# A change to a kernel

A Trainium2 kernel in raw Bass. Each change is traced through the code before it is run; then its result is given, and at the end why.

## The inputs

From the reference program:

~~~python
D_MODEL = 1024
BATCH = 1
SEQ = 128
DEPTH = 2
DEC_BATCH = 1
DEC_SEQ = 128
PAST_LEN = 128
GRID_W = 64
EPS = 1e-6
MIN_GATE = 1e-30
ROPE_BASE = 10000.0
Q_BLOCK = 128
H_DA = 8
DA_QK = 32
DA_V = 64
H_RET = 4
RET_DK = 64
RET_DV = 64
RET_CHUNK = 64
H_HG = 4
HG_DK = 64
HG_DV = 64
HG_CHUNK = 16
D_DA_QK = H_DA * 2 * DA_QK
D_DA_V = H_DA * DA_V
D_RET_QK = H_RET * RET_DK
D_RET_V = H_RET * RET_DV
D_HG_K = H_HG * HG_DK
D_HG_V = H_HG * HG_DV
IN_SPLITS = (D_DA_QK, D_DA_QK, D_DA_V,
             D_RET_QK, D_RET_QK, D_RET_V, D_RET_V,
             D_HG_K, D_HG_K, D_HG_K, D_HG_V, D_HG_V)
D_IN = 2 * D_DA_QK + D_DA_V + 2 * D_RET_QK + 2 * D_RET_V + 3 * D_HG_K + 2 * D_HG_V
D_MIX = D_DA_V + D_RET_V + D_HG_V
N_EXPERTS = 16
N_GROUPS = 4
EXPERTS_PER_GROUP = 4
TOP_K = 2
D_EXPERT = 512
MASKED_SCORE = -2.0
kernel_name = "hybrid_diffusion_prefix_step"
~~~

The reference program's inputs, by name, type and shape:

~~~text
x_prompt: float32 [1, 128, 1024]
x_sample: float32 [1, 128, 1024]
cache_k: float32 [1, 2, 128, 8, 2, 32]
cache_v: float32 [1, 2, 128, 8, 64]
state_ret: float32 [1, 2, 2, 4, 64, 64]
state_hgrn: float32 [1, 2, 2, 4, 64, 64]
c: float32 [1, 1024]
c_ctx: float32 [1024]
w_in: float32 [2, 1024, 3840]
w_out: float32 [2, 1024, 1024]
w_ada: float32 [2, 1024, 6144]
b_ada: float32 [2, 6144]
norm_mix: float32 [2, 1024]
norm_ffn: float32 [2, 1024]
da_qnorm: float32 [2, 32]
da_knorm: float32 [2, 32]
da_lambda: float32 [2, 4, 32]
da_subln: float32 [2, 64]
ret_decay: float32 [2, 2, 4]
ret_norm: float32 [2, 64]
hg_lb: float32 [2, 256]
hg_norm: float32 [2, 64]
w_router: float32 [1024, 16]
router_bias: float32 [16]
w_gate: float32 [2, 16, 1024, 512]
w_up: float32 [2, 16, 1024, 512]
w_down: float32 [2, 16, 512, 1024]
~~~

## The kernel

This version passes the check below. Parts that the changes do not touch are left out, as marked.

~~~python
import math
from contextlib import ExitStack
import numpy as np
import concourse.bass as bass
from concourse import mybir
from concourse.alu_op_type import AluOpType as ALU
P = 128
D = 1024
KC = D // P
L = 2
NG = 2
D_IN = 3840
NH, DQ, DV = 8, 32, 64
HR, DR = 4, 64
NE, DE = 16, 512
KE = DE // P
SLOTS = 64
EPS = 1e-6
C_DAQ, C_DAK, C_DAV = 0, 512, 1024
C_RQ, C_RK, C_RV, C_RG = 1536, 1792, 2048, 2304
C_GQ, C_GFF, C_GFB, C_GI, C_GG = 2560, 2816, 3072, 3328, 3584
LEVELS = (64, 32, 16, 8, 4, 2, 1)
NLV = len(LEVELS)
RING = 6
KH = KC // 2
BLK = 512
N_IN = (D_IN + BLK - 1) // BLK
FAR = 1024.0
LN_LOW = 2.0 ** -60
GRID_W = 64
def host_constants():
    t = np.arange(P)
    c = {}
    c["ident"] = np.eye(P)
    masks = []
    for b in LEVELS:
        pair = (t[:, None] // (2 * b)) == (t[None, :] // (2 * b))
        fwd = pair & (t[:, None] // b % 2 == 0) & (t[None, :] // b % 2 == 1)
        masks += [fwd, fwd.T]
    c["masks"] = np.stack(masks, 1).reshape(P, -1)
    steps = []
    for b in LEVELS:
        fwd, bwd = np.zeros((P, P)), np.zeros((P, P))
        for i in t:
            base = i - i % (2 * b)
            mid, end = base + b, base + 2 * b
            if i >= mid:
                fwd[mid:i + 1, i] = 1
                bwd[mid:i, i] = 1
            else:
                fwd[i + 1:mid, i] = 1
                bwd[i:mid, i] = 1
        steps += [fwd, bwd]
    u, i = t[:, None], t[None, :]
    steps += [u <= i, u >= i]
    steps += [u > i, u < i]
    c["steps"] = np.stack(steps, 1).reshape(P, -1)
    c["dist"] = np.stack([np.maximum(i - u, 0), np.maximum(u - i, 0)], 1).reshape(P, -1)
    c["inpos"] = np.where(u < 64, i + 1, P - i) * np.ones((P, P))
    c["endpos"] = np.stack([P - 1 - t, t], 1)
    c["quarter"] = (t[:, None] // DQ == np.arange(4)[None, :])
    c["pick"] = np.stack([((u % 32 == g) | (u == NG)) * np.ones((P, P)) for g in range(NG)], 1).reshape(P, -1)
    c["pick2"] = (t[:, None] % 32 == np.arange(NG)[None, :]) | (t[:, None] == NG)
    rows = P // GRID_W
    inv = 10000.0 ** (-np.arange(DQ // 4) / (DQ // 4))
    ang = np.concatenate([np.repeat(np.arange(rows), GRID_W)[:, None] * inv, np.tile(np.arange(GRID_W), rows)[:, None] * inv], -1)
    c["cos"] = np.repeat(np.cos(ang), 2, axis=1)
    sn = np.sin(ang)
    c["sin"] = np.stack([-sn, sn], -1).reshape(P, DQ)
    c["slot"] = np.tile(np.arange(SLOTS)[None], (P, 1))
    c["rank4"] = np.tile(np.arange(4, 0, -1)[None], (P, 1))
    c["rank16"] = np.tile(np.arange(NE, 0, -1)[None], (P, 1))
    li = [0.8 - 0.6 * math.exp(-0.3 * l) for l in range(L)]
    c["lami"] = np.tile(np.array([[a, 1.0 - a] for a in li]).reshape(1, -1), (P, 1))
    return {k: np.ascontiguousarray(v, dtype=np.float32) for k, v in c.items()}
class Ledger:
    def __init__(self, known):
        self.totals, self.labels = known or ({}, {})
        self.count, self.found, self.where = {}, {}, "start"
    def made(self, sem, label=None, n=1):
        key = (sem, self.where)
        self.count[key] = self.count.get(key, 0) + n
        if label is not None:
            self.found[label] = (sem, self.where, self.count[key])
        return self.where, self.count[key]
    def value(self, sem, where, n, layer, rounds, turn):
        t = {w: self.totals.get((sem, w), 0) for w in ("start", "layer", "turn", "after")}
        if where == "start":
            return n
        v = n + t["start"]
        if t["layer"] + t["after"]:
            v = layer * (t["layer"] + t["after"]) + v
        if where != "layer":
            v = v + t["layer"]
        if t["turn"]:
            v = (turn if where == "turn" else rounds * TURNS) * t["turn"] + v
        return v
TURNS = NE // 2
class Counts:
    def __init__(self, led, sem):
        self.led, self.sem, self.l, self.rounds, self.t = led, sem, 0, 0, 0
        self.last = None
    def value(self, sem, where, n):
        return self.led.value(sem, where, n, self.l, self.rounds, self.t)
    def of(self, *label):
        if label not in self.led.labels:
            self.led.found.setdefault("missing", set()).add(label)
        return self.sem(self.led.labels.get(label, ("none",))[0])
    def at(self, *label):
        sem, where, n = self.led.labels.get(label, ("none", "start", 1))
        return self.value(sem, where, n)
    def makes(self, *label):
        self.last = (label[0], *self.led.made(label[0], label))
        return self.sem(label[0])
    def last_value(self):
        return self.value(*self.last)
    def claim(self, b):
        where, n = self.led.made(f"bank{b}_claim")
        t = self.led.totals
        for w in ("layer", "turn", "after"):
            t[(f"bank{b}_free", w)] = t.get((f"bank{b}_full", w), 0)
        return self.value(f"bank{b}_free", where, n - 1)
    def fills(self, b, *label):
        self.led.made(f"bank{b}_full", label)
        return self.sem(f"bank{b}_full")
    def freed(self, read, *label):
        sem, where, n = self.led.labels.get(read, ("bank0_full", "start", 1))
        sem = sem.replace("_full", "_free")
        if label:
            self.led.found[label] = (sem, where, n)
        self.last = (sem, where, n)
        return self.sem(sem)
    def bank(self, *read):
        return int(self.led.labels.get(read, ("bank0_full",))[0][4])
    def loads(self, s):
        where, n = self.led.made(f"slot{s}_turn")
        t = self.led.totals
        for w in ("start", "layer", "turn", "after"):
            t[(f"slot{s}_loaded", w)] = 16 * t.get((f"slot{s}_turn", w), 0)
        return self.value(f"slot{s}_loaded", where, 16 * n)
def build(nc, io, known):
    f32 = mybir.dt.float32
    AF = mybir.ActivationFunctionType
    AX = mybir.AxisListType.X
    led = Ledger(known)
    ap = io["ap"]
    v = nc.vector
    with ExitStack() as ctx:
        sems = {}
        def S(name):
            if name not in sems:
                sems[name] = ctx.enter_context(nc.semaphore(name))
            return sems[name]
        def sb(name, *shape):
            return ctx.enter_context(nc.sbuf_tensor(name, [P, *shape], f32))
        ps = ctx.enter_context(nc.psum_tensor("ps", [P, 8, BLK], f32))
# ... lines 157 to 159 left out
        xs = sb("xs", NG, D)
        hnT = sb("hnT", KC, NG * P)
        gateR = sb("gateR", 2, D)
        modT = sb("modT", 4, KC, NG)
        C = {n: sb("c_" + n, a.shape[1]) for n, a in io["consts"].items()}
        condT, silT, sile = sb("condT", NG, KC), sb("silT", KC, 32), sb("sile", NG, KC)
        lbt, oml = sb("lbt", L, 256), sb("oml", 256)
        epsc = sb("epsc", 1)
        nrmT = sb("nrmT", 2, KC)
        wqk, lamp = sb("wqk", 2, DQ), sb("lamp", 4, DQ)
        subln, rnorm, hnorm = sb("subln", DV), sb("rnorm", DR), sb("hnorm", DR)
        rdec, rdecH = sb("rdec", 2 * HR), sb("rdecH", HR)
# ... lines 172 to 176 left out
        stat = sb("stat", NG, 64)
        sq, t1, t2, t3, t4 = sb("sq", D), sb("t1", D), sb("t2", BLK), sb("t3", BLK), sb("t4", BLK)
# ... lines 179 to 190 left out
        ef = eP[:].rearrange("p a b c -> p (a b c)")
        A = ef[:, 0:4 * BLK].rearrange("p (z r h t) -> p z r h t", z=2, r=2, h=HR)
        lbin = ef[:, 0:BLK].rearrange("p (l n) -> p l n", l=L)
        gbuf1 = ef[:, 0:NG * D].rearrange("p (g n) -> p g n", g=NG)
        wP = hnT[:].rearrange("p k t -> p (k t)").rearrange("p (hh hd t) -> p hh hd t", hh=2, hd=4)
        rkd = sb("rkd", HR, 2, DR)
        hkd = rkd
# ... lines 198 to 203 left out
        roundsi = ctx.enter_context(nc.sbuf_tensor("roundsi", [P, L + 1], mybir.dt.int32))
        rt = sb("rt", 14, NG, NE)
        pf = proj[:].rearrange("p g n -> p (g n)")
        modR = pf[:, 0:4 * D]
        ge, gs, act = (pf[:, i * BLK:(i + 1) * BLK] for i in range(3))
        actT = pf[:, 3 * BLK:4 * BLK].rearrange("p (k s) -> p k s", k=KE)
        xT = pf[:, 4 * BLK:6 * BLK].rearrange("p (k s) -> p k s", k=KC)
        ys = pf[:, 6 * BLK:8 * BLK].rearrange("p (h n) -> p h n", h=2)
        seat, seatG, seatT = (pf[:, 6 * D + i * NG * P:6 * D + (i + 1) * NG * P].rearrange("p (g s) -> p g s", g=NG) for i in range(3))
        rows = xs[:].rearrange("p g (k q) -> p g k q", k=KC)
# ... lines 214 to 222 left out
        def one(i):
            return bass.ds(i, 1)
        def count_of_rounds(e, i):
            e.sem_inc(S("rounds_seen"), 1)
            return e.value_load(roundsi[0:1, one(i)], min_val=0, max_val=4 * L)
        @block.sync
        def _(sp):
# ... lines 230 to 232 left out
            for s in range(RING):
                sp.sem_inc(c.makes(f"slot{s}_used"), 1)
            def load(dst_cols, src):
                s = n_loads[0] % RING
                n_loads[0] += 1
                where, n = led.made(f"slot{s}_load")
                t = led.totals
                for w in ("layer", "turn", "after"):
                    t[(f"slot{s}_used", w)] = t.get((f"slot{s}_load", w), 0)
                sp.wait_ge(S(f"slot{s}_used"), c.value(f"slot{s}_used", where, n - 1))
                sp.dma_start(dst_cols(s), src).then_inc(S(f"slot{s}_loaded"), 16)
            with sp.Fori(0, L) as l:
                c.l = l
                sp.wait_ge(S("rounds"), l + 1)
                c.rounds = count_of_rounds(sp, l)
                led.where = "layer"
                for i in range(12):
                    for r in range(2):
                        load(lambda s: ring[:, s:s + 1], w_ada[:, one(l), KH * r:KH * (r + 1), i * BLK:(i + 1) * BLK])
                for i in range(N_IN):
                    n = min(BLK, D_IN - i * BLK)
                    for r in range(2):
                        load(lambda s: ring[:, s:s + 1, :, 0:n], w_in[:, one(l), KH * r:KH * (r + 1), i * BLK:i * BLK + n])
                for i in range(4):
                    for r in range(2):
                        load(lambda s: ring[:, s:s + 1, :, 0:256], w_out[:, one(l), KH * r:KH * (r + 1), i * 256:(i + 1) * 256])
                until = sp.alloc_register("rounds_until")
# ... lines 260 to 276 left out
        def _(pe):
# ... lines 278 to 280 left out
            def mm(*a, **k):
                ins = nc.tensor.matmul(*a, **k)
                return ins
            def pay(ins):
                if owed:
                    ins.then_inc(S(f"slot{owed.pop(0)}_used"), 1)
                return ins
            def slot():
                s = n_slots[0] % RING
                n_slots[0] += 1
                pe.wait_ge(S(f"slot{s}_loaded"), c.loads(s))
                return s
            def sweep(out, lhs, rhs, n, free_group=False):
                for k in range(n):
                    last = mm(out, lhs(k), rhs(k), start=(k == 0), stop=(k == n - 1), skip_group_check=free_group)
                    if k < n - 1:
                        pay(last)
                return last
            def step_pattern(i, d):
                return C["steps"][:, (2 * i + d) * P:(2 * i + d + 1) * P]
            def bank_of_transposes(label, sources, b=None):
                if b is None:
                    b = n_tr[0] % 2
                    n_tr[0] += 1
                pe.wait_ge(S(f"bank{b}_free"), c.claim(b))
                for i, src in enumerate(sources):
                    last = nc.tensor.transpose(ps[:, b, i * P:(i + 1) * P], src, C["ident"][:])
                    if i < len(sources) - 1:
                        pay(last)
                last.then_inc(c.fills(b, *label), 1)
            def by_feature(stage, rows):
                for g in range(NG):
                    pe.wait_ge(c.of(rows, g), c.at(rows, g))
                    xv = xs[:, g].rearrange("p (q k) -> p k q", k=KC)
                    for h in range(2):
                        bank_of_transposes((stage + "T", g, h), [xv[:, 4 * h + k, :] for k in range(4)])
                for g in range(NG):
                    for h in range(2):
                        pe.wait_ge(c.of(stage + "S", g, h), c.at(stage + "S", g, h))
            for b in range(8):
                pe.sem_inc(c.makes(f"bank{b}_free"), 1)
            pe.wait_ge(c.of("start_dma"), c.at("start_dma"))
            pe.wait_ge(c.of("silT"), c.at("silT"))
            with pe.Fori(0, L) as l:
                c.l = l
                pe.wait_ge(S("rounds"), l + 1)
                c.rounds = count_of_rounds(pe, l)
                led.where = "layer"
                for i in range(12):
                    b = 4 + i % 4
                    pe.wait_ge(S(f"bank{b}_free"), c.claim(b))
                    for r in range(2):
                        s = slot()
# ... lines 334 to 336 left out
                                pay(last)
                        owed.append(s)
                    last.then_inc(c.fills(b, "mod", i), 1)
                pe.wait_ge(c.of("bias"), c.at("bias"))
                pe.wait_ge(S(f"bank{0}_free"), c.claim(0))
                for a in range(4):
                    mv = modR[:, a * D:(a + 1) * D].rearrange("p (q k) -> p k q", k=KC)
                    for k in range(KC):
                        at = (a * KC + k) * NG
                        last = mm(ps[:, 0, at:at + NG], mv[:, k, :], C["pick2"][:], start=True, stop=True)
                        if k < 7:
                            pay(last)
                last.then_inc(c.fills(0, "modT"), 1)
                def spread_gate(a):
                    for g in range(NG):
                        for h in range(2):
                            b = 2 * g + h
                            pe.wait_ge(S(f"bank{b}_free"), c.claim(b))
                            last = mm(ps[:, b, :], C["pick"][:, g * P:(g + 1) * P], gateR[:, a, h * BLK:(h + 1) * BLK], start=True, stop=True)
                            last.then_inc(c.fills(b, "gateP", a, g, h), 1)
                by_feature("hn1", "xn1")
                nb = 0
                for i in range(N_IN):
                    ss = [slot(), slot()]
                    n = min(BLK, D_IN - i * BLK)
                    for g in range(NG):
                        b = 2 + nb % 6
                        nb += 1
                        pe.wait_ge(S(f"bank{b}_free"), c.claim(b))
                        last = sweep(ps[:, b, 0:n], lambda k: hnT[:, k, g * P:(g + 1) * P], lambda k: ring[:, ss[k // KH], k % KH, 0:n], KC)
                        last.then_inc(c.fills(b, "projP", i, g), 1)
                    owed.extend(ss)
                pe.wait_ge(c.of("params"), c.at("params"))
                for g in range(NG):
                    nk = 1 + g
                    pe.wait_ge(c.of("qkn", g), c.at("qkn", g))
# ... lines 373 to 380 left out
                    for hh in range(2):
                        for j in range(4):
                            pe.wait_ge(S(f"bank{4 + j}_free"), c.claim(4 + j))
                            for mi in range(2):
                                m = 2 * hh + mi
# ... lines 386 to 436 left out
                    def decays(lv):
                        b = 4 + lv % 2
                        pe.wait_ge(S(f"bank{b}_free"), c.claim(b))
                        for h in range(HR):
                            for d in range(2):
                                last = mm(ps[64 * d:64 * d + 64, b, h * P:(h + 1) * P], la[:, d, h, :], C["steps"][:, (2 * lv + d) * P:(2 * lv + d + 1) * P], start=True, stop=True)
                        last.then_inc(c.fills(b, "level", g, lv), 1)
# ... lines 444 to 453 left out
                    def scores(lv):
                        if lv >= 0:
                            pe.wait_ge(c.of("klv", g, lv), c.at("klv", g, lv))
                            pe.wait_ge(c.of("qlv", g, lv), c.at("qlv", g, lv))
                        for r in range(2 if lv >= 0 else 1):
                            pe.wait_ge(S(f"bank{2 + r}_free"), c.claim(2 + r))
                            q = slice(64 * r, 64 * r + 64)
                            for h in range(HR):
                                k_, q_ = (klv[q, lv % 2, h, :], qlv[q, lv % 2, h, :]) if lv >= 0 else (hkT[:, h, :], hqT[:, h, :])
                                last = mm(ps[:, 2 + r, h * P:(h + 1) * P], k_, q_, start=True, stop=True)
                            last.then_inc(c.fills(2 + r, "hS", g, lv, r), 1)
                    def head(h):
                        return ps[64 * (h % 2):64 * (h % 2) + 64, 7, (h // 2) * P:(h // 2 + 1) * P]
                    def values(lv):
                        for r in range(2 if lv >= 0 else 1):
                            pe.wait_ge(c.of("hA", g, lv, r), c.at("hA", g, lv, r))
                            for h in range(HR):
                                end = not g and lv == NLV - 1 and r == 1
                                last = mm(head(h), proj[:, g, C_GI + h * DR:C_GI + (h + 1) * DR], A[:, lv % 2, r, h, :], start=(lv < 0 and h < 2), stop=end, skip_group_check=True)
                        if lv < NLV - 1:
                            last.then_inc(c.makes("hV", g, lv), 1)
                        return last
# ... lines 476 to 485 left out
                    if g:
                        pe.wait_ge(c.of("hqi", g), c.at("hqi", g))
                        for h in range(HR):
                            last = mm(head(h), s0h[:, h, :], hqi[:, h, :], start=False, stop=True, skip_group_check=True)
                    last.then_inc(c.fills(7, "hoT", g), 1)
                    pe.wait_ge(c.of("hoTs", g), c.at("hoTs", g))
                    bank_of_transposes(("ho", g), [oT[:, m, :] for m in range(2)], 2)
                    if not g:
                        pe.wait_ge(c.of("hkd", g), c.at("hkd", g))
                        pe.wait_ge(S(f"bank{3}_free"), c.claim(3))
                        for h in range(HR):
                            last = mm(ps[:, 3, h * DR:(h + 1) * DR], hkd[:, h].rearrange("p r d -> p (r d)"), proj[:, g, C_GI + h * DR:C_GI + (h + 1) * DR], start=True, stop=True)
                        last.then_inc(c.fills(3, "hstate", g), 1)
                by_feature("mix", "mixed")
                spread_gate(0)
                for n in range(4):
                    ss = [slot(), slot()]
                    for g in range(NG):
                        b = 4 + 2 * (n % 2) + g
                        pe.wait_ge(S(f"bank{b}_free"), c.claim(b))
                        last = sweep(ps[:, b, 0:256], lambda k: hnT[:, k, g * P:(g + 1) * P], lambda k: ring[:, ss[k // KH], k % KH, 0:256], KC)
                        last.then_inc(c.fills(b, "out", n, g), 1)
                    owed.extend(ss)
                by_feature("hn2", "xn2")
                pe.wait_ge(S(f"bank{2}_free"), c.claim(2))
                for g in range(NG):
                    last = sweep(ps[:, 2, g * NE:(g + 1) * NE], lambda k: hnT[:, k, g * P:(g + 1) * P], lambda k: wrt[:, k, :], KC)
                last.then_inc(c.fills(2, "router"), 1)
                for g in range(NG):
                    for h in range(2):
# ... lines 516 to 586 left out
        def _(dve):
# ... lines 588 to 590 left out
            def st(ins, *label):
                ins.then_inc(c.makes(*(label or ("dve_step",))), 1)
                dve.wait_ge(S(c.last[0]), c.last_value())
            def red(out, in_, op=ALU.add):
                return v.tensor_reduce(out=out, in_=in_, axis=AX, op=op)
            def cols(a, g, n, h=HR):
                return proj[:, g, a:a + n].rearrange("p (h d) -> p h d", h=h)
# ... lines 598 to 615 left out
                st(tt(lbin[:, l_], lbin[:, l_], t1[:, 256:512], ALU.mult))
            st(tt(t1[:, 0:256], lbin[:, 0], lbin[:, 1], ALU.add))
            st(tt(lbt[:, 0], lbin[:, 0], lbin[:, 0], ALU.subtract))
            st(tt(lbt[:, 1], t1[:, 0:256], lbin[:, 0], ALU.subtract))
            with dve.Fori(0, L) as l:
                c.l = l
                dve.wait_ge(S("rounds"), l + 1)
                c.rounds = count_of_rounds(dve, l)
                led.where = "layer"
                dve.wait_ge(c.of("params"), c.at("params"))
                lb = lbt[:, one(l)]
                st(ts(oml[:], lb.rearrange("p l n -> p (l n)"), -1.0, 1.0, ALU.mult, ALU.add))
                st(v.tensor_copy(lams[:], C["lami"][:, bass.ds(l * 2, 2)]))
                st(tt(t1[:, 0:32], lamp[:, 0], lamp[:, 1], ALU.mult))
# ... lines 630 to 641 left out
                for d, half in enumerate((decT[:], tb)):
                    st(tt(half, half, C["steps"][:, (2 * NLV + d) * P:(2 * NLV + d + 1) * P].rearrange("p (o t) -> p o t", o=1).broadcast_to([P, HR, P]), ALU.mult))
                st(tt(decT[:], decT[:], tb, ALU.add), "decS", 0)
                dve.wait_ge(c.of("modT"), c.at("modT"))
                v.tensor_copy(modT[:].rearrange("p a k g -> p (a k g)"), ps[:, 0, 0:64]).then_inc(c.freed(("modT",)), 1)
                dve.wait_ge(S(c.last[0]), c.last_value())
                for a in range(2):
                    st(stt(out=modT[:, 2 * a + 1], in0=modT[:, 2 * a + 1], scalar=1.0, in1=nrmT[:, a].rearrange("p (k o) -> p k o", o=1).broadcast_to([P, KC, NG]), op0=ALU.add, op1=ALU.mult), "modS", a)
                def normed(stage):
                    for g in range(NG):
                        dve.wait_ge(c.of(stage + "r", g), c.at(stage + "r", g))
                        st(ts(xs[:, g], x[:, g], stat[:, g, 2:3], None, ALU.mult), stage, g)
                def shifted(stage, a):
                    for h in range(2):
                        dve.wait_ge(c.of(stage + "T", 0, h), c.at(stage + "T", 0, h))
                        b = c.bank(stage + "T", 0, h)
                        for k in range(4):
                            kc = 4 * h + k
                            ins = ts(hnT[:, kc, 0:P], ps[:, b, k * P:(k + 1) * P], modT[:, 2 * a + 1, kc, 0:1], modT[:, 2 * a, kc, 0:1], ALU.mult, ALU.add)
                        ins.then_inc(c.freed((stage + "T", 0, h), stage + "S", 0, h), 1)
                        dve.wait_ge(S(c.last[0]), c.last_value())
                normed("xn1")
                shifted("hn1", 0)
                nb = 0
                for i in range(N_IN):
                    n = min(BLK, D_IN - i * BLK)
                    dve.wait_ge(c.of("projP", i, 0), c.at("projP", i, 0))
                    b = 2 + nb % 6
                    nb += 2
                    v.tensor_copy(proj[:, 0, i * BLK:i * BLK + n], ps[:, b, 0:n]).then_inc(c.freed(("projP", i, 0), "projS", i, 0), 1)
                    dve.wait_ge(S(c.last[0]), c.last_value())
                def group_norm(read, b, n, w, g, base, src_label):
                    m = n * 64
                    dve.wait_ge(c.of(src_label + "q", g), c.at(src_label + "q", g))
                    st(red(stat[:, g, 16:16 + n], sq[:, 0:m].rearrange("p (h d) -> p h d", h=n)), src_label + "m", g)
                    dve.wait_ge(c.of(src_label + "r", g), c.at(src_label + "r", g))
                    out = xs[:, g, base:base + m].rearrange("p (h d) -> p h d", h=n)
                    tt(out, ps[:, b, 0:m].rearrange("p (h d) -> p h d", h=n), stat[:, g, 16:16 + n].rearrange("p (h o) -> p h o", o=1).broadcast_to([P, n, 64]), ALU.mult).then_inc(c.freed(read), 1)
                    dve.wait_ge(S(c.last[0]), c.last_value())
                    ins = tt(out, out, w[:].rearrange("p (o d) -> p o d", o=1).broadcast_to([P, n, 64]), ALU.mult)
                    return ins, out
                def swish(src, e_label, g, out, label):
                    dve.wait_ge(c.of(e_label, g), c.at(e_label, g))
                    st(ts(t4[:, 0:256], t4[:, 0:256], 1.0, None, ALU.add))
                    st(v.reciprocal(t4[:, 0:256], t4[:, 0:256]))
                    st(out(t4[:, 0:256].rearrange("p (h d) -> p h d", h=HR)), *label)
# ... lines 688 to 783 left out
                    def masked(lv):
                        if lv >= 1:
                            dve.wait_ge(c.of("hV", g, lv - 2), c.at("hV", g, lv - 2))
                        for r in range(2 if lv >= 0 else 1):
                            m = C["ident"][:] if lv < 0 else C["masks"][:, (2 * lv + r) * P:(2 * lv + r + 1) * P]
                            dve.wait_ge(c.of("hS", g, lv, r), c.at("hS", g, lv, r))
                            src = ps[:, 2 + r].rearrange("p (h t) -> p h t", h=HR)
                            tt(A[:, lv % 2, r], src, m.rearrange("p (o t) -> p o t", o=1).broadcast_to([P, HR, P]), ALU.mult).then_inc(c.freed(("hS", g, lv, r), "hA", g, lv, r), 1)
                            dve.wait_ge(S(c.last[0]), c.last_value())
                    def scaled_queries(lv):
                        dve.wait_ge(c.of("ex", g, lv), c.at("ex", g, lv))
                        st(tt(qlv[:, lv % 2], hqT, ex[:, lv % 2], ALU.mult), "qlv", g, lv)
# ... lines 796 to 845 left out
                def first_best(vals, rank, n, pick, tmp):
                    m = stat[:, 0, 0:NG]
                    bc = lambda a: a.rearrange("p (g o) -> p g o", o=1).broadcast_to([P, NG, n])
                    st(red(m, vals, ALU.max))
                    st(tt(tmp, vals, bc(m), ALU.is_equal))
                    st(tt(tmp, tmp, C[rank][:].rearrange("p (o e) -> p o e", o=1).broadcast_to([P, NG, n]), ALU.mult))
                    st(red(m, tmp, ALU.max))
                    st(tt(pick, tmp, bc(m), ALU.is_equal))
# ... lines 854 to 871 left out
                            v.tensor_copy(xs[:, g, h * BLK:(h + 1) * BLK], ps[:, b]).then_inc(c.freed(("rows", g, h), "rowsS", g, h), 1)
# ... lines 873 to 927 left out
        def _(acte):
            c = Counts(led, S)
            led.where = "start"
            def st(ins, *label):
                ins.then_inc(c.makes(*(label or ("act_step",))), 1)
                acte.wait_ge(S(c.last[0]), c.last_value())
            act_ = nc.scalar.activation
            def ex_(out, in_, scale=1.0, **k):
                return act_(out, in_, AF.Exp, scale=scale, **k)
            def rstd(g, cols_, n, label):
                a = stat[:, g, cols_]
                st(act_(a, a, AF.Ln, bias=epsc[:, 0:1], scale=1.0 / n))
                st(ex_(a, a, -0.5), *label)
            def evac(read, out, *label, fn=None):
                acte.wait_ge(c.of(*read), c.at(*read))
                b = c.bank(*read)
                src = ps[:, b]
                (nc.scalar.copy(out, src) if fn is None else fn(src)).then_inc(c.freed(read, *label), 1)
                acte.wait_ge(S(c.last[0]), c.last_value())
# ... lines 947 to 956 left out
            with acte.Fori(0, L) as l:
# ... lines 958 to 960 left out
                led.where = "layer"
                def squares(stage):
                    for g in range(NG):
                        if stage == "xn1":
                            acte.wait_ge(S("x2"), c.value("x2", "layer", 0))
                        else:
                            acte.wait_ge(c.of("x1", g), c.at("x1", g))
                        st(act_(sq[:], x[:, g], AF.Square, accum_out=stat[:, g, 2:3]))
                        rstd(g, slice(2, 3), D, (stage + "r", g))
                acte.wait_ge(S("mixed"), c.value("mixed", "layer", 0))
                row = lambda name: ap[name][one(l)].rearrange("l n -> (l n)")
                rb = lambda name, a, n: ap[name][one(l), a:a + n].broadcast_to([P, n])
                bT = lambda r: r.rearrange("l (p k) -> p (l k)", k=KC)
                loads = [(nrmT[:, 0], bT(ap["norm_mix"][one(l)])), (nrmT[:, 1], bT(ap["norm_ffn"][one(l)]))]
                loads += [(wqk[:, 0], rb("da_qnorm", 0, DQ)), (wqk[:, 1], rb("da_knorm", 0, DQ)),
                          (lamp[:].rearrange("p a d -> p (a d)"), ap["da_lambda"].rearrange("l a d -> l (a d)")[one(l)].broadcast_to([P, 4 * DQ])),
                          (subln[:], rb("da_subln", 0, DV)), (rnorm[:], rb("ret_norm", 0, DR)), (hnorm[:], rb("hg_norm", 0, DR)),
                          (ctxk[:], ap["cache_k"][0].rearrange("l t h r d -> t l (h r d)")[:, one(l)].rearrange("t l n -> t (l n)")),
# ... lines 979 to 986 left out
                for dst, src in loads:
                    acte.dma_start(dst, src).then_inc(S("params"), 16)
                led.made("params", ("params",), 16 * len(loads))
                def store(dst, src):
                    acte.dma_start(dst, src).then_inc(S("stored"), 16)
                    led.made("stored", ("stored",), 16)
                acte.wait_ge(c.of("params"), c.at("params"))
                acte.wait_ge(c.of("lamsum", 0), c.at("lamsum", 0))
                st(ex_(lam[:, 2:4], lam[:, 0:2]), "lamexp", 0)
                led.found[("lamexp",)] = led.found[("lamexp", 0)]
# ... lines 997 to 999 left out
                acte.wait_ge(c.of("rdecn", 0), c.at("rdecn", 0))
                acte.wait_ge(S("x2"), c.value("x2", "layer", 0))
                for d in range(2):
                    for h in range(HR):
# ... lines 1004 to 1009 left out
                for d in range(2):
                    st(ex_(decend[:, :, d], rdec[:, d * HR:(d + 1) * HR], C["endpos"][:, d:d + 1]), "decend", d)
                led.found[("decend",)] = led.found[("decend", 1)]
                squares("xn1")
                acte.wait_ge(S("stored"), c.value("stored", "layer", 0))
                acte.wait_ge(S("bias"), c.value("bias", "layer", 0))
                for i in range(12):
                    vec, h = divmod(i, 2)
                    to = gateR[:, vec // 3] if vec % 3 == 2 else modR[:, (vec - vec // 3) * D:(vec - vec // 3 + 1) * D]
                    evac(("mod", i), to[:, h * BLK:(h + 1) * BLK], "modR", i)
                for i in range(12):
                    acte.wait_ge(c.of("modR", i), c.at("modR", i))
                rows = [(modR[NG:NG + 1, a * D:(a + 1) * D], vec) for a, vec in enumerate((0, 1, 3, 4))] + [(gateR[NG:NG + 1, a], vec) for a, vec in enumerate((2, 5))]
                for dst, vec in rows:
                    acte.dma_start(dst, ap["b_ada"][one(l), vec * D:(vec + 1) * D]).then_inc(S("bias"), 16)
                led.made("bias", ("bias",), 16 * len(rows))
                def shifted(stage, a):
                    acte.wait_ge(c.of("modS", 1), c.at("modS", 1))
                    for h in range(2):
                        acte.wait_ge(c.of(stage + "T", 1, h), c.at(stage + "T", 1, h))
                        b = c.bank(stage + "T", 1, h)
                        for k in range(4):
                            kc = 4 * h + k
                            ins = act_(hnT[:, kc, P:2 * P], ps[:, b, k * P:(k + 1) * P], AF.Identity, bias=modT[:, 2 * a, kc, 1:2], scale=modT[:, 2 * a + 1, kc, 1:2])
                        ins.then_inc(c.freed((stage + "T", 1, h), stage + "S", 1, h), 1)
                        acte.wait_ge(S(c.last[0]), c.last_value())
                shifted("hn1", 0)
                for i in range(N_IN):
                    n = min(BLK, D_IN - i * BLK)
                    evac(("projP", i, 1), None, "projS", i, 1, fn=lambda src: nc.scalar.copy(proj[:, 1, i * BLK:i * BLK + n], src[:, 0:n]))
                def square_of(read, n, label, g):
                    acte.wait_ge(c.of(*read), c.at(*read))
                    b = c.bank(*read)
                    st(act_(sq[:, 0:n], ps[:, b, 0:n], AF.Square), label + "q", g)
                    acte.wait_ge(c.of(label + "m", g), c.at(label + "m", g))
                    rstd(g, slice(16, 16 + n // 64), 64, (label + "r", g))
# ... lines 1046 to 1157 left out
                def scaled_keys(g):
                    for lv in range(NLV):
                        pool.wait_ge(c.of("hkTs", g), c.at("hkTs", g))
                        pool.wait_ge(c.of("ex", g, lv), c.at("ex", g, lv))
                        if lv >= 2:
                            pool.wait_ge(c.of("hS", g, lv - 2, 1), c.at("hS", g, lv - 2, 1))
                        g_.tensor_tensor(klv[:, lv % 2], hkT, ex[:, lv % 2], ALU.mult).then_inc(c.makes("klv", g, lv), 1)
                        pool.wait_ge(S(c.last[0]), c.last_value())
# ... lines 1166 to 1169 left out
_INS = ["x_prompt", "x_sample", "cache_k", "cache_v", "state_ret", "state_hgrn", "c", "c_ctx", "w_in", "w_out", "w_ada", "b_ada",
        "norm_mix", "norm_ffn", "da_qnorm", "da_knorm", "da_lambda", "da_subln", "ret_decay", "ret_norm", "hg_lb", "hg_norm",
        "w_router", "router_bias", "w_gate", "w_up", "w_down"]
_OUTS = [("o_yp", (1, P, D)), ("o_ys", (1, P, D)), ("o_k", (1, L, P, NH, 2, DQ)), ("o_v", (1, L, P, NH, DV)),
         ("o_ret", (1, L, 2, HR, DR, DR)), ("o_hg", (1, L, 2, HR, DR, DR))]
def kernel(**inputs):
# ... lines 1176 to 1181 left out
    for _ in range(3):
        nc = bacc.Bacc("TRN2", target_bir_lowering=False, num_devices=1)
        dram = {n: nc.dram_tensor(n, a.shape, mybir.dt.from_np(a.dtype), kind="ExternalInput").ap() for n, a in arrays.items()}
        outs = {n: nc.dram_tensor("out_" + n, shape, mybir.dt.float32, kind="ExternalOutput").ap() for n, shape in _OUTS}
# ... lines 1186 to 1192 left out
~~~

## The check

Each version is built for the chip and then run in the instruction-level simulator with its race detector on. The run must end, and the outputs must be finite and agree with the reference within bounds. A version can fail by a data race, a semaphore race, a deadlock, NaN or inf, wrong values, a read of memory that it has not written, or a refusal by the build. The simulator fills memory that was never written with NaN and refuses most reads of bytes that still belong to an earlier tile. The race detector takes semaphore waits and drains, with what follows from them, as order. Queue order serves between TensorE's matmuls and transposes, except in the row-tile case below; on another engine it does not order a compute instruction's write after an earlier compute instruction's read, whatever the distance. It also counts as data races, when nothing orders them, two engines on one PSUM bank and 32-partition quadrant, reads included; two matmuls from different row tiles of one tiling mode into one bank and quadrant; and two Pool instructions in which different Q7 cores both read or both write the same 16 partitions, the cores being counted from each operand's start partition. A wait on an engine's compute instruction covers its earlier compute instructions. Most reads of SBUF or PSUM bytes last written under another tensor's name are refused, padding included.

## Change 1, to the kernel above

~~~diff
--- before.py
+++ after.py
@@ -26,6 +26,7 @@
 BLK = 512
 N_IN = (D_IN + BLK - 1) // BLK
 FAR = 1024.0
+N_MOD1 = 2 * D // BLK
 LN_LOW = 2.0 ** -60
 GRID_W = 64
 def host_constants():
@@ -165,7 +166,7 @@
         condT, silT, sile = sb("condT", NG, KC), sb("silT", KC, 32), sb("sile", NG, KC)
         lbt, oml = sb("lbt", L, 256), sb("oml", 256)
         epsc = sb("epsc", 1)
-        nrmT = sb("nrmT", 2, KC)
+        nrmT, badaT = sb("nrmT", 2, KC), sb("badaT", 4, KC)
         wqk, lamp = sb("wqk", 2, DQ), sb("lamp", 4, DQ)
         subln, rnorm, hnorm = sb("subln", DV), sb("rnorm", DR), sb("hnorm", DR)
         rdec, rdecH = sb("rdec", 2 * HR), sb("rdecH", HR)
@@ -191,6 +192,7 @@
         ef = eP[:].rearrange("p a b c -> p (a b c)")
         A = ef[:, 0:4 * BLK].rearrange("p (z r h t) -> p z r h t", z=2, r=2, h=HR)
         lbin = ef[:, 0:BLK].rearrange("p (l n) -> p l n", l=L)
+        modR = ef[:, 0:4 * D]
         gbuf1 = ef[:, 0:NG * D].rearrange("p (g n) -> p g n", g=NG)
         wP = hnT[:].rearrange("p k t -> p (k t)").rearrange("p (hh hd t) -> p hh hd t", hh=2, hd=4)
         rkd = sb("rkd", HR, 2, DR)
@@ -204,7 +206,6 @@
         roundsi = ctx.enter_context(nc.sbuf_tensor("roundsi", [P, L + 1], mybir.dt.int32))
         rt = sb("rt", 14, NG, NE)
         pf = proj[:].rearrange("p g n -> p (g n)")
-        modR = pf[:, 0:4 * D]
         ge, gs, act = (pf[:, i * BLK:(i + 1) * BLK] for i in range(3))
         actT = pf[:, 3 * BLK:4 * BLK].rearrange("p (k s) -> p k s", k=KE)
         xT = pf[:, 4 * BLK:6 * BLK].rearrange("p (k s) -> p k s", k=KC)
@@ -246,13 +247,16 @@
                 sp.wait_ge(S("rounds"), l + 1)
                 c.rounds = count_of_rounds(sp, l)
                 led.where = "layer"
-                for i in range(12):
+                def load_ada(i):
                     for r in range(2):
                         load(lambda s: ring[:, s:s + 1], w_ada[:, one(l), KH * r:KH * (r + 1), i * BLK:(i + 1) * BLK])
+                for i in range(N_MOD1):
+                    load_ada(i)
                 for i in range(N_IN):
                     n = min(BLK, D_IN - i * BLK)
                     for r in range(2):
                         load(lambda s: ring[:, s:s + 1, :, 0:n], w_in[:, one(l), KH * r:KH * (r + 1), i * BLK:i * BLK + n])
+                    load_ada(N_MOD1 + i)
                 for i in range(4):
                     for r in range(2):
                         load(lambda s: ring[:, s:s + 1, :, 0:256], w_out[:, one(l), KH * r:KH * (r + 1), i * 256:(i + 1) * 256])
@@ -309,11 +313,15 @@
                         pay(last)
                 last.then_inc(c.fills(b, *label), 1)
             def by_feature(stage, rows):
+                transposed(stage, rows)
+                copied(stage)
+            def transposed(stage, rows):
                 for g in range(NG):
                     pe.wait_ge(c.of(rows, g), c.at(rows, g))
                     xv = xs[:, g].rearrange("p (q k) -> p k q", k=KC)
                     for h in range(2):
                         bank_of_transposes((stage + "T", g, h), [xv[:, 4 * h + k, :] for k in range(4)])
+            def copied(stage):
                 for g in range(NG):
                     for h in range(2):
                         pe.wait_ge(c.of(stage + "S", g, h), c.at(stage + "S", g, h))
@@ -326,8 +334,7 @@
                 pe.wait_ge(S("rounds"), l + 1)
                 c.rounds = count_of_rounds(pe, l)
                 led.where = "layer"
-                for i in range(12):
-                    b = 4 + i % 4
+                def modulation(i, b):
                     pe.wait_ge(S(f"bank{b}_free"), c.claim(b))
                     for r in range(2):
                         s = slot()
@@ -337,16 +344,24 @@
                                 pay(last)
                         owed.append(s)
                     last.then_inc(c.fills(b, "mod", i), 1)
-                pe.wait_ge(c.of("bias"), c.at("bias"))
-                pe.wait_ge(S(f"bank{0}_free"), c.claim(0))
-                for a in range(4):
-                    mv = modR[:, a * D:(a + 1) * D].rearrange("p (q k) -> p k q", k=KC)
-                    for k in range(KC):
-                        at = (a * KC + k) * NG
-                        last = mm(ps[:, 0, at:at + NG], mv[:, k, :], C["pick2"][:], start=True, stop=True)
-                        if k < 7:
-                            pay(last)
-                last.then_inc(c.fills(0, "modT"), 1)
+                def modulation_by_feature(norm):
+                    pe.wait_ge(c.of("modR", 2 * norm), c.at("modR", 2 * norm))
+                    pe.wait_ge(c.of("modR", 2 * norm + 1), c.at("modR", 2 * norm + 1))
+                    pe.wait_ge(S(f"bank{0}_free"), c.claim(0))
+                    for a in range(2):
+                        mv = modR[:, (2 * norm + a) * D:(2 * norm + a + 1) * D].rearrange("p (q k) -> p k q", k=KC)
+                        for k in range(KC):
+                            at = (a * KC + k) * NG
+                            last = mm(ps[:, 0, at:at + NG], mv[:, k, :], C["pick2"][:], start=True, stop=True)
+                            if k < 7:
+                                pay(last)
+                    last.then_inc(c.fills(0, "modT", norm), 1)
+                modulation(0, 4)
+                modulation(1, 5)
+                transposed("hn1", "xn1")
+                modulation(2, 6)
+                modulation(3, 7)
+                modulation_by_feature(0)
                 def spread_gate(a):
                     for g in range(NG):
                         for h in range(2):
@@ -354,7 +369,9 @@
                             pe.wait_ge(S(f"bank{b}_free"), c.claim(b))
                             last = mm(ps[:, b, :], C["pick"][:, g * P:(g + 1) * P], gateR[:, a, h * BLK:(h + 1) * BLK], start=True, stop=True)
                             last.then_inc(c.fills(b, "gateP", a, g, h), 1)
-                by_feature("hn1", "xn1")
+                for g in range(NG):
+                    for h in range(2):
+                        pe.wait_ge(c.of(f"hn1S{g}", h), c.at(f"hn1S{g}", h))
                 nb = 0
                 for i in range(N_IN):
                     ss = [slot(), slot()]
@@ -366,6 +383,8 @@
                         last = sweep(ps[:, b, 0:n], lambda k: hnT[:, k, g * P:(g + 1) * P], lambda k: ring[:, ss[k // KH], k % KH, 0:n], KC)
                         last.then_inc(c.fills(b, "projP", i, g), 1)
                     owed.extend(ss)
+                    modulation(N_MOD1 + i, i % 2)
+                modulation_by_feature(1)
                 pe.wait_ge(c.of("params"), c.at("params"))
                 for g in range(NG):
                     nk = 1 + g
@@ -497,6 +516,7 @@
                             last = mm(ps[:, 3, h * DR:(h + 1) * DR], hkd[:, h].rearrange("p r d -> p (r d)"), proj[:, g, C_GI + h * DR:C_GI + (h + 1) * DR], start=True, stop=True)
                         last.then_inc(c.fills(3, "hstate", g), 1)
                 by_feature("mix", "mixed")
+                pe.wait_ge(c.of("bias"), c.at("bias"))
                 spread_gate(0)
                 for n in range(4):
                     ss = [slot(), slot()]
@@ -616,13 +636,35 @@
                 st(tt(lbin[:, l_], lbin[:, l_], t1[:, 256:512], ALU.mult))
             st(tt(t1[:, 0:256], lbin[:, 0], lbin[:, 1], ALU.add))
             st(tt(lbt[:, 0], lbin[:, 0], lbin[:, 0], ALU.subtract))
-            st(tt(lbt[:, 1], t1[:, 0:256], lbin[:, 0], ALU.subtract))
+            st(tt(lbt[:, 1], t1[:, 0:256], lbin[:, 0], ALU.subtract), "bounds", 0)
             with dve.Fori(0, L) as l:
                 c.l = l
                 dve.wait_ge(S("rounds"), l + 1)
                 c.rounds = count_of_rounds(dve, l)
                 led.where = "layer"
+                def normed(stage):
+                    for g in range(NG):
+                        dve.wait_ge(c.of(stage + "r", g), c.at(stage + "r", g))
+                        st(ts(xs[:, g], x[:, g], stat[:, g, 2:3], None, ALU.mult), stage, g)
+                def modulation_by_feature(norm):
+                    dve.wait_ge(c.of("modT", norm), c.at("modT", norm))
+                    both = modT[:, 2 * norm:2 * norm + 2]
+                    tt(both.rearrange("p a k g -> p (a k) g"), ps[:, 0, 0:2 * KC * NG].rearrange("p (k g) -> p k g", g=NG),
+                       badaT[:, 2 * norm:2 * norm + 2].rearrange("p a (k o) -> p (a k) o", o=1).broadcast_to([P, 2 * KC, NG]), ALU.add).then_inc(c.freed(("modT", norm)), 1)
+                    dve.wait_ge(S(c.last[0]), c.last_value())
+                    st(stt(out=modT[:, 2 * norm + 1], in0=modT[:, 2 * norm + 1], scalar=1.0, in1=nrmT[:, norm].rearrange("p (k o) -> p k o", o=1).broadcast_to([P, KC, NG]), op0=ALU.add, op1=ALU.mult), "modS", norm)
+                normed("xn1")
+                for h in range(2):
+                    dve.wait_ge(c.of("hn1T", 0, h), c.at("hn1T", 0, h))
+                    b = c.bank("hn1T", 0, h)
+                    v.tensor_copy(hnT[:, KH * h:KH * (h + 1), 0:P], ps[:, b].rearrange("p (k t) -> p k t", k=KH)).then_inc(c.freed(("hn1T", 0, h)), 1)
+                    dve.wait_ge(S(c.last[0]), c.last_value())
                 dve.wait_ge(c.of("params"), c.at("params"))
+                modulation_by_feature(0)
+                for k in range(KC):
+                    ins = ts(hnT[:, k, 0:P], hnT[:, k, 0:P], modT[:, 1, k, 0:1], modT[:, 0, k, 0:1], ALU.mult, ALU.add)
+                    if k % KH == KH - 1:
+                        ins.then_inc(c.makes("hn1S0", k // KH), 1)
                 lb = lbt[:, one(l)]
                 st(ts(oml[:], lb.rearrange("p l n -> p (l n)"), -1.0, 1.0, ALU.mult, ALU.add))
                 st(v.tensor_copy(lams[:], C["lami"][:, bass.ds(l * 2, 2)]))
@@ -642,16 +684,8 @@
                 for d, half in enumerate((decT[:], tb)):
                     st(tt(half, half, C["steps"][:, (2 * NLV + d) * P:(2 * NLV + d + 1) * P].rearrange("p (o t) -> p o t", o=1).broadcast_to([P, HR, P]), ALU.mult))
                 st(tt(decT[:], decT[:], tb, ALU.add), "decS", 0)
-                dve.wait_ge(c.of("modT"), c.at("modT"))
-                v.tensor_copy(modT[:].rearrange("p a k g -> p (a k g)"), ps[:, 0, 0:64]).then_inc(c.freed(("modT",)), 1)
-                dve.wait_ge(S(c.last[0]), c.last_value())
-                for a in range(2):
-                    st(stt(out=modT[:, 2 * a + 1], in0=modT[:, 2 * a + 1], scalar=1.0, in1=nrmT[:, a].rearrange("p (k o) -> p k o", o=1).broadcast_to([P, KC, NG]), op0=ALU.add, op1=ALU.mult), "modS", a)
-                def normed(stage):
-                    for g in range(NG):
-                        dve.wait_ge(c.of(stage + "r", g), c.at(stage + "r", g))
-                        st(ts(xs[:, g], x[:, g], stat[:, g, 2:3], None, ALU.mult), stage, g)
                 def shifted(stage, a):
+                    dve.wait_ge(c.of("modS", a), c.at("modS", a))
                     for h in range(2):
                         dve.wait_ge(c.of(stage + "T", 0, h), c.at(stage + "T", 0, h))
                         b = c.bank(stage + "T", 0, h)
@@ -660,8 +694,6 @@
                             ins = ts(hnT[:, kc, 0:P], ps[:, b, k * P:(k + 1) * P], modT[:, 2 * a + 1, kc, 0:1], modT[:, 2 * a, kc, 0:1], ALU.mult, ALU.add)
                         ins.then_inc(c.freed((stage + "T", 0, h), stage + "S", 0, h), 1)
                         dve.wait_ge(S(c.last[0]), c.last_value())
-                normed("xn1")
-                shifted("hn1", 0)
                 nb = 0
                 for i in range(N_IN):
                     n = min(BLK, D_IN - i * BLK)
@@ -670,6 +702,7 @@
                     nb += 2
                     v.tensor_copy(proj[:, 0, i * BLK:i * BLK + n], ps[:, b, 0:n]).then_inc(c.freed(("projP", i, 0), "projS", i, 0), 1)
                     dve.wait_ge(S(c.last[0]), c.last_value())
+                modulation_by_feature(1)
                 def group_norm(read, b, n, w, g, base, src_label):
                     m = n * 64
                     dve.wait_ge(c.of(src_label + "q", g), c.at(src_label + "q", g))
@@ -972,6 +1005,7 @@
                 rb = lambda name, a, n: ap[name][one(l), a:a + n].broadcast_to([P, n])
                 bT = lambda r: r.rearrange("l (p k) -> p (l k)", k=KC)
                 loads = [(nrmT[:, 0], bT(ap["norm_mix"][one(l)])), (nrmT[:, 1], bT(ap["norm_ffn"][one(l)]))]
+                loads += [(badaT[:, a], bT(ap["b_ada"][one(l), vec * D:(vec + 1) * D])) for a, vec in enumerate((0, 1, 3, 4))]
                 loads += [(wqk[:, 0], rb("da_qnorm", 0, DQ)), (wqk[:, 1], rb("da_knorm", 0, DQ)),
                           (lamp[:].rearrange("p a d -> p (a d)"), ap["da_lambda"].rearrange("l a d -> l (a d)")[one(l)].broadcast_to([P, 4 * DQ])),
                           (subln[:], rb("da_subln", 0, DV)), (rnorm[:], rb("ret_norm", 0, DR)), (hnorm[:], rb("hg_norm", 0, DR)),
@@ -990,6 +1024,26 @@
                 def store(dst, src):
                     acte.dma_start(dst, src).then_inc(S("stored"), 16)
                     led.made("stored", ("stored",), 16)
+                squares("xn1")
+                acte.wait_ge(S("stored"), c.value("stored", "layer", 0))
+                acte.wait_ge(S("bias"), c.value("bias", "layer", 0))
+                acte.wait_ge(c.of("bounds", 0), c.at("bounds", 0))
+                def modulation(i):
+                    vec, h = divmod(i, 2)
+                    to = gateR[:, vec // 3] if vec % 3 == 2 else modR[:, (vec - vec // 3) * D:(vec - vec // 3 + 1) * D]
+                    name = ("gateR", i) if vec % 3 == 2 else ("modR", vec - vec // 3) if h else ("modRh", vec)
+                    evac(("mod", i), to[:, h * BLK:(h + 1) * BLK], *name)
+                modulation(0)
+                modulation(1)
+                for h in range(2):
+                    evac(("hn1T", 1, h), None, fn=lambda src: nc.scalar.copy(hnT[:, KH * h:KH * (h + 1), P:2 * P], src.rearrange("p (k t) -> p k t", k=KH)))
+                modulation(2)
+                modulation(3)
+                acte.wait_ge(c.of("modS", 0), c.at("modS", 0))
+                for k in range(KC):
+                    ins = act_(hnT[:, k, P:2 * P], hnT[:, k, P:2 * P], AF.Identity, bias=modT[:, 0, k, 1:2], scale=modT[:, 1, k, 1:2])
+                    if k % KH == KH - 1:
+                        ins.then_inc(c.makes("hn1S1", k // KH), 1)
                 acte.wait_ge(c.of("params"), c.at("params"))
                 acte.wait_ge(c.of("lamsum", 0), c.at("lamsum", 0))
                 st(ex_(lam[:, 2:4], lam[:, 0:2]), "lamexp", 0)
@@ -1010,21 +1064,8 @@
                 for d in range(2):
                     st(ex_(decend[:, :, d], rdec[:, d * HR:(d + 1) * HR], C["endpos"][:, d:d + 1]), "decend", d)
                 led.found[("decend",)] = led.found[("decend", 1)]
-                squares("xn1")
-                acte.wait_ge(S("stored"), c.value("stored", "layer", 0))
-                acte.wait_ge(S("bias"), c.value("bias", "layer", 0))
-                for i in range(12):
-                    vec, h = divmod(i, 2)
-                    to = gateR[:, vec // 3] if vec % 3 == 2 else modR[:, (vec - vec // 3) * D:(vec - vec // 3 + 1) * D]
-                    evac(("mod", i), to[:, h * BLK:(h + 1) * BLK], "modR", i)
-                for i in range(12):
-                    acte.wait_ge(c.of("modR", i), c.at("modR", i))
-                rows = [(modR[NG:NG + 1, a * D:(a + 1) * D], vec) for a, vec in enumerate((0, 1, 3, 4))] + [(gateR[NG:NG + 1, a], vec) for a, vec in enumerate((2, 5))]
-                for dst, vec in rows:
-                    acte.dma_start(dst, ap["b_ada"][one(l), vec * D:(vec + 1) * D]).then_inc(S("bias"), 16)
-                led.made("bias", ("bias",), 16 * len(rows))
                 def shifted(stage, a):
-                    acte.wait_ge(c.of("modS", 1), c.at("modS", 1))
+                    acte.wait_ge(c.of("modS", a), c.at("modS", a))
                     for h in range(2):
                         acte.wait_ge(c.of(stage + "T", 1, h), c.at(stage + "T", 1, h))
                         b = c.bank(stage + "T", 1, h)
@@ -1033,10 +1074,16 @@
                             ins = act_(hnT[:, kc, P:2 * P], ps[:, b, k * P:(k + 1) * P], AF.Identity, bias=modT[:, 2 * a, kc, 1:2], scale=modT[:, 2 * a + 1, kc, 1:2])
                         ins.then_inc(c.freed((stage + "T", 1, h), stage + "S", 1, h), 1)
                         acte.wait_ge(S(c.last[0]), c.last_value())
-                shifted("hn1", 0)
                 for i in range(N_IN):
                     n = min(BLK, D_IN - i * BLK)
                     evac(("projP", i, 1), None, "projS", i, 1, fn=lambda src: nc.scalar.copy(proj[:, 1, i * BLK:i * BLK + n], src[:, 0:n]))
+                    modulation(N_MOD1 + i)
+                for i in (4, 5, 10, 11):
+                    acte.wait_ge(c.of("gateR", i), c.at("gateR", i))
+                for a in range(2):
+                    vec = 2 + 3 * a
+                    acte.dma_start(gateR[NG:NG + 1, a], ap["b_ada"][one(l), vec * D:(vec + 1) * D]).then_inc(S("bias"), 16)
+                led.made("bias", ("bias",), 32)
                 def square_of(read, n, label, g):
                     acte.wait_ge(c.of(*read), c.at(*read))
                     b = c.bank(*read)
~~~

### Trace

1. Hunks in order.
- `N_MOD1 = 2 * D // BLK` = 4; new SBUF tensor `badaT` [P,4,8].
- `modR` moves from `pf` (`proj`) to `ef[:, 0:4 * D]` (`eP`).
- sync: loads ada 0..3, then alternates w_in i with ada 4+i.
- tensor: `by_feature` is split; `modulation(i, b)` uses banks 4..7, then 0/1; `modulation_by_feature(norm)` runs twice on bank 0; `hn1S0`/`hn1S1` waits replace the hn1S ones; the `bias` wait moves before `spread_gate(0)`.
- vector: label `bounds`; `normed("xn1")` first; raw copies into `hnT`, then in-place shift; bias added from `badaT`.
- scalar: four more `params` DMAs; squares and modulation earlier; in-place shift; only gate biases go through `bias`, now 32.

2. Ring order. N_IN = ceil(3840/512) = 8, so sync issues ada 0..3 (8 loads), then eight times w_in i (2) and ada 4+i (2), then w_out 8: 48 loads, a multiple of RING=6. The tensor queue takes `modulation` 0..3 (two slots each), then `ss = [slot(), slot()]` and `modulation(N_MOD1 + i, i % 2)`. The order matches; i=7 gives modulation 11.

3. Can a slot stay owed while its next load is awaited? After a sweep `owed.extend(ss)` holds two; the next `slot()` needs the turn six slots earlier, and the sweep's seven `pay(last)` calls have already cleared older ones. After modulation 3, `modulation_by_feature(0)` pays further. No slot cycle appears. The innermost lines of `modulation` are partly left out: kernel; the diff only turns the loop into a function of i and b.

4. Banks. hn1 transposes make four turns over banks 0/1 (`n_tr % 2`): the first two are freed by vector, the last two by scalar. With an even starting `n_tr`, g1 h0 waits for vector's copy of g0 h0. Modulations 2 and 3 take 6 and 7, and norm 0 takes bank 0 after `claim(0)`. Inside the projection loop modulations 4..11 alternate 0,1 while projections use `2 + nb % 6`, so 2..7. Norm 1 claims bank 0 after modulation 10 is freed. Every fill has one `freed`: `("mod", i)` by scalar, `("modT", norm)` by vector, `hn1T` by its owner. Two engines never hold one bank without the claim between them.

5. Deadlock at the head of a layer? Scalar issues `params`, squares, evacuates mod 0, 1, hn1T(1,0), hn1T(1,1), mod 2, 3, then waits `modS 0`. Tensor issues mod 0, 1, transposes, mod 2, 3, then waits `modR` 0 and 1. Vector does `normed`, copies hn1T(0,h), waits `params` (already issued), then `modT 0`, and makes `modS 0`. Each wait names something issued ahead of it; `lamsum` comes from vector later, and scalar asks for it only after the shift. No cycle.

6. Labels. In `modulation(i)`: i=1 names ("modR",0), i=3 ("modR",1), i=7 vec 3 names ("modR",2), i=9 vec 4 names ("modR",3). Tensor waits for 2*norm and 2*norm+1. The first halves are earlier scalar instructions and are covered. Gates are i = 4, 5, 10, 11, exactly the tuple waited before the bias DMA. These labels sit on bank free semaphores, whose increments are serialised by claims.

7. Values. The matmul writes column (a*8+k)*2+g; vector reads `ps[:, 0, 0:32]` as (a k) g and adds `badaT` as (a k) broadcast over g. `badaT` uses `bT`, feature p*8+k, as `nrmT` and the `"p (q k) -> p k q"` view do. Vectors (0,1,3,4) give shift, scale, shift, scale. Then (scale+1)*nrm. One PSUM input and one SBUF input are legal for VectorE, as the Trainium skill's PSUM page allows at most one from PSUM.

8. Does `pick2` still add row NG? Yes, `(t == NG)`, and row 2 of `modR` no longer receives the bias. It now holds the matmul result for column 2 of `silT` [KC,32]. Only NG=2 conditions exist and the matmul has 32 columns, so columns 2..31 are fill; if zero, row 2 is zero and the bias enters once, through `badaT`. If they were not zero, the result would be wrong. The line filling `silT` is left out: kernel. Nothing printed contradicts zero fill.

9. `modR` in `eP`: width 4096 floats must exist; `eP`'s shape is left out: kernel. Who else uses those bytes? `lbin` at start: its last reader makes `bounds`, awaited by scalar before modulation 0. `gbuf1` and `A` of the previous layer: scalar waits `x2` inside `squares`, the end of the residual; the exact maker is left out. Within the layer, norm 1's matmuls read `modR` before any attention matmul, so exponentials written after an attention score wait are after those reads. `A` is later still.

10. `proj` rewritten in layer 1 while `stored` DMAs read it? Scalar waits `stored` before modulation 0, tensor waits `modR 0`, and projections follow, so vector's `projP` wait carries the order.

11. In-place shift. Vector copies raw transposes with a wait each, and `st` waits `modS 0` before the eight `ts`. Increments at k=3 and k=7 give `hn1S0` counts 1 and 2; scalar does the same on `hn1S1`. Tensor waits for all four before reading `hnT`. The vector's next instruction writes `oml`, untouched by these reads. The later `modT[:, 2:4]` write is disjoint from the `modT[:, 0:2]` scalars.

12. Removed waits. Vector's `normed` now precedes everything, but still waits `xn1r`, behind scalar's `x2`, so the old readers of `xs` in the expert phase are behind it as far as printed. Decay work (`tb`) now runs after `hnT` is filled; `tb`'s definition is left out: kernel, so an overlap with `hnT` cannot be asserted. `badaT` is reloaded only after the previous layer's `mixed`, long after norm 1 read it.

13. `bias`: two DMAs of 16, `led.made("bias", ("bias",), 32)`; tensor waits for the full count before `spread_gate(0)`, and `spread_gate(1)` follows. Rows of `gateR` were written and awaited first. Agreement holds. SBUF growth is 128 bytes per partition.

14. Weighing. No certain fault appears. The riskiest new access is scalar's write of `modR` into `eP`, closed by `acte.wait_ge(c.of("bounds", 0), ...)` in layer 0 and the `x2` wait in `squares` afterwards. Remaining doubt lies in the unseen `silT` fill, `eP` width and `tb`. The forecast is a pass.

Verdict before the run: it passes the check (chance of passing: 72 in 100).

### Result

The version passed the check.

## Why change 1 passed

A near version failed with a semaphore race:

~~~text
SemaphoreRace: PE (I-690) waits for semaphore $131 hn1S >= 1, which can be met by DVE (I-2824) (incremented it to 1) and also by DVE (I-2824) (incremented it to 1), DVE (I-2828) (incremented it to 4): on hardware the wait may pass after either.
~~~

From that version to this one:

~~~diff
--- before.py
+++ after.py
@@ -370,5 +370,7 @@
                             last = mm(ps[:, b, :], C["pick"][:, g * P:(g + 1) * P], gateR[:, a, h * BLK:(h + 1) * BLK], start=True, stop=True)
                             last.then_inc(c.fills(b, "gateP", a, g, h), 1)
-                copied("hn1")
+                for g in range(NG):
+                    for h in range(2):
+                        pe.wait_ge(c.of(f"hn1S{g}", h), c.at(f"hn1S{g}", h))
                 nb = 0
                 for i in range(N_IN):
@@ -663,5 +665,5 @@
                     ins = ts(hnT[:, k, 0:P], hnT[:, k, 0:P], modT[:, 1, k, 0:1], modT[:, 0, k, 0:1], ALU.mult, ALU.add)
                     if k % KH == KH - 1:
-                        ins.then_inc(c.makes("hn1S", 0, k // KH), 1)
+                        ins.then_inc(c.makes("hn1S0", k // KH), 1)
                 lb = lbt[:, one(l)]
                 st(ts(oml[:], lb.rearrange("p l n -> p (l n)"), -1.0, 1.0, ALU.mult, ALU.add))
@@ -1042,5 +1044,5 @@
                     ins = act_(hnT[:, k, P:2 * P], hnT[:, k, P:2 * P], AF.Identity, bias=modT[:, 0, k, 1:2], scale=modT[:, 1, k, 1:2])
                     if k % KH == KH - 1:
-                        ins.then_inc(c.makes("hn1S", 1, k // KH), 1)
+                        ins.then_inc(c.makes("hn1S1", k // KH), 1)
                 acte.wait_ge(c.of("params"), c.at("params"))
                 acte.wait_ge(c.of("lamsum", 0), c.at("lamsum", 0))
~~~

The easiest break was the signal that the in-place shift of `hnT` is done. Two engines make it: vector for columns 0:P, scalar for P:2*P, and nothing orders them against each other.

The near version had both call `c.makes("hn1S", g, k // KH)`. The Ledger in the code numbers increments per semaphore name in build order, so vector's two get 1 and 2 and scalar's get 3 and 4. At run time either engine may go first. The message bears this out in part: `hn1S >= 1` can be met by vector's I-2824 alone or by I-2824 and I-2828 together, and I-2828 is seen bringing the count to 4, not to 2 as vector's second increment is numbered in the build; it does not list scalar's increments. I-2824 and I-2828 are likely the k=3 and k=7 `ts`.

The rule is that an increment which a wait does not count, and which could meet it in place of one that it counts, must be ordered after that wait or after the increments that it counts. Here `c.makes("hn1S0", k // KH)` and `c.makes("hn1S1", k // KH)` give each engine its own semaphore, counting 1 then 2 in that engine's order, and the tensor queue waits with `c.of(f"hn1S{g}", h)`.

In the near version the tensor queue appears to wait through all four counts before the projections, so its values would probably have been right (no comparison of its values is shown).

On a chip. No chip run of this version is shown, and a pass in the simulator leaves that open.

The trace in hindsight. Step 11 decided it: it recounted `hn1S0` as 1 and 2, gave scalar the same on `hn1S1`, and found all four waits before the `hnT` read. It did not ask what a semaphore shared by the two engines would do, which is the near version's fault. Step 6's care about labels covers the bank semaphores only.

Left-out lines carried step 8 (the `silT` fill), step 9 (the width of `eP` and its later writers), step 12 (`tb`) and part of step 3. The pass settles these for the simulator: row NG of `modR` adds nothing that breaks the bounds, `modR` fits, and no overlap raced.

To carry over. When work that signals one consumer is split between two engines with no order between them, check that each engine increments its own semaphore or that the consumer waits only for the full count, since lower thresholds numbered in build order on a shared one can be met by either engine's increments.
